# Fourth seven-product step in two branch units, with the on-chip scratch pools re-stacked to hold its sums, and later first-unit A21 copies

A Trainium2 kernel in Tile, reviewed for correctness before it was run.

## The reference

~~~python
import jax, jax.numpy as jnp
from jax import lax
import numpy as np
D_MODEL = 4096
BATCH = 1
SEQ = 256
DEPTH = 1
N_BRANCHES = 2
POOL_WIDTH = D_MODEL // 2
CONV_WIDTH = D_MODEL // 2
POOL_WINDOWS = (2, 4, 8, 16)
N_POOL_GROUPS = len(POOL_WINDOWS)
POOL_GROUP_DIM = POOL_WIDTH // N_POOL_GROUPS
CONV_K = 3
NORM_EPS = 1e-6
SPLIT_SIZES = (POOL_WIDTH, POOL_WIDTH, CONV_WIDTH, CONV_WIDTH, CONV_WIDTH, CONV_WIDTH,
               N_BRANCHES * D_MODEL)
PROJ_WIDTH = sum(SPLIT_SIZES)
SPLIT_POINTS = tuple(int(v) for v in np.cumsum(SPLIT_SIZES)[:-1])
kernel_name = "hybrid_pool_shortconv_gated_merge"
def rmsnorm(x, w):
    xf = x.astype(jnp.float32)
    y = xf * lax.rsqrt(jnp.mean(xf * xf, axis=-1, keepdims=True) + NORM_EPS)
    return (y * w.astype(jnp.float32)).astype(x.dtype)
def causal_multiscale_pool(u, pool_w, pool_scale):
    b, s, _ = u.shape
    ug = u.reshape(b, s, N_POOL_GROUPS, POOL_GROUP_DIM).astype(jnp.float32)
    cs = lax.cumsum(ug, axis=1)
    cs_pad = jnp.concatenate([jnp.zeros((b, 1, N_POOL_GROUPS, POOL_GROUP_DIM), jnp.float32), cs], axis=1)
    t1 = jnp.arange(1, s + 1, dtype=jnp.float32)
    pooled = []
    for g, w in enumerate(POOL_WINDOWS):
        upper = cs_pad[:, 1:, g]
        lower = jnp.concatenate([jnp.zeros((b, w - 1, POOL_GROUP_DIM), jnp.float32),
                                 cs_pad[:, : s + 1 - w, g]], axis=1)
        count = jnp.minimum(t1, jnp.float32(w))[None, :, None]
        pooled.append((upper - lower) / count - ug[:, :, g])
    pooled = jnp.stack(pooled, axis=2).astype(u.dtype)
    mixed = jnp.einsum('bsgc,gcd->bsgd', pooled, pool_w)
    return mixed.reshape(b, s, POOL_WIDTH) * pool_scale
def causal_gated_shortconv(u, b_gate, c_gate, conv_w, conv_b):
    s = u.shape[1]
    v = c_gate * u
    vpad = jnp.pad(v, ((0, 0), (CONV_K - 1, 0), (0, 0)))
    y = conv_b + sum(conv_w[k] * vpad[:, k:k + s] for k in range(CONV_K))
    return b_gate * y
def setup_inputs(seed: int = 0) -> dict:
    key = jax.random.key(seed)
    ks = jax.random.split(key, 11)
    d = D_MODEL
    x = jax.random.normal(ks[0], (BATCH, SEQ, d), jnp.float32)
    norm_w = 1.0 + 0.02 * jax.random.normal(ks[1], (DEPTH, d), jnp.float32)
    w_in = jax.random.normal(ks[2], (DEPTH, d, PROJ_WIDTH), jnp.float32) * d ** -0.5
    pool_w = jax.random.normal(ks[3], (DEPTH, N_POOL_GROUPS, POOL_GROUP_DIM, POOL_GROUP_DIM), jnp.float32) * POOL_GROUP_DIM ** -0.5
    pool_scale = 1.0 + 0.1 * jax.random.normal(ks[4], (DEPTH, POOL_WIDTH), jnp.float32)
    conv_w = jax.random.normal(ks[5], (DEPTH, CONV_K, CONV_WIDTH), jnp.float32) * CONV_K ** -0.5
    conv_b = 0.02 * jax.random.normal(ks[6], (DEPTH, CONV_WIDTH), jnp.float32)
    gate_b = 0.02 * jax.random.normal(ks[7], (DEPTH, N_BRANCHES, d), jnp.float32)
    w_branch = jax.random.normal(ks[8], (DEPTH, N_BRANCHES, POOL_WIDTH, d), jnp.float32) * POOL_WIDTH ** -0.5
    w_out = jax.random.normal(ks[9], (DEPTH, d, d), jnp.float32) * d ** -0.5
    final_norm_w = 1.0 + 0.02 * jax.random.normal(ks[10], (d,), jnp.float32)
    return {"x": x, "norm_w": norm_w, "w_in": w_in, "pool_w": pool_w,
            "pool_scale": pool_scale, "conv_w": conv_w, "conv_b": conv_b,
            "gate_b": gate_b, "w_branch": w_branch, "w_out": w_out,
            "final_norm_w": final_norm_w}
def reference(x, norm_w, w_in, pool_w, pool_scale, conv_w, conv_b, gate_b, w_branch, w_out, final_norm_w):
    b, s, d = x.shape
    for l in range(DEPTH):
        h = rmsnorm(x, norm_w[l])
        proj = jnp.einsum('bsd,de->bse', h, w_in[l])
        u_p, z_p, u_c, b_c, c_c, z_c, g_logit = jnp.split(proj, SPLIT_POINTS, axis=-1)
        y_pool = causal_multiscale_pool(u_p, pool_w[l], pool_scale[l]) * jax.nn.silu(z_p)
        y_conv = causal_gated_shortconv(u_c, b_c, c_c, conv_w[l], conv_b[l]) * jax.nn.silu(z_c)
        ys = jnp.stack([y_pool, y_conv], axis=2)
        br = jnp.einsum('bsnc,ncd->bsnd', ys, w_branch[l])
        gates = jax.nn.sigmoid(g_logit.reshape(b, s, N_BRANCHES, d) + gate_b[l])
        merged = jnp.sum(gates * br, axis=2)
        x = x + jnp.einsum('bsd,de->bse', merged, w_out[l])
    return rmsnorm(x, final_norm_w)
_drawn_inputs = setup_inputs
def setup_inputs(seed=0):
    import zlib
    import numpy as np
    out = dict(_drawn_inputs(seed))
    spreads = {}
    factors = {'norm_w': 3.857, 'conv_b': 40.237, 'gate_b': 8.0, 'final_norm_w': 8.125, 'pool_scale': 8.0}
    for name, (base, spread) in spreads.items():
        noise = np.random.default_rng([zlib.crc32(name.encode()), seed]).standard_normal(out[name].shape)
        drawn = base * np.exp(spread * noise) if base else spread * noise
        out[name] = __import__('jax').numpy.asarray(drawn.astype(out[name].dtype))
    for name, factor in factors.items():
        out[name] = (out[name] * factor).astype(out[name].dtype)
    return out
~~~

## The kernel before

This version passed the check below.

Parts that the change does not touch are left out, as marked.

~~~python
from collections import deque
from contextlib import ExitStack
import concourse.bass as bass
import concourse.tile as tile
from concourse import mybir
from concourse._compat import with_exitstack
from concourse.masks import make_identity
F32 = mybir.dt.float32
F32R = mybir.dt.float32r
BF16 = mybir.dt.bfloat16
AF = mybir.ActivationFunctionType
ALU = mybir.AluOpType
P = 128
T = 256
D = 4096
HALF = D // 2
NU = 1024
NH = 512
EPS = 1e-6
WINDOWS = (2, 4, 8, 16)
KB = 256
ND, NS, NB = 8, 6, 2
CELLS = 26
NRAW = 4
NSUM = 5
EARLY = 3
AHEAD = 4
TICK = 6
WARM = 23
TAIL = 3
FIRST = (0, 1, 8, 2, 9, 3, 10, 11, 4, 12, 13, 5, 14, 6, 15, 7)
OPENED = 12
EIGHT3 = "PPPSPSSPSPSPSPSS"
NINE = "PSPSPSPSSPSPSSPS"
TEN_B = ("PSPSSPSSP", "SSPSSPS")
TEN_P = "PSPSSPSSSPSSPSSP"
HOST = "PPBPPMMPSSSPSSSPSSS"
SEVEN4 = "PPPPSPSPSPSPSSPS"
EIGHT4 = "PPPPSPSPSSPSSPSS"
TEN = "PSPSSPSSPSSPSSPS"
OUT3 = "PSPSSPSPSSPSSPPP"
B0 = "PPPPSPSP"
B1 = "PSPSPSPP"
B1_FIRST = "PPSPSPSP"
B0_FOUR = "PPPSSPSS"
@with_exitstack
def hybrid_block(ctx: ExitStack, tc: tile.TileContext, x, xc, prm, rows_in, w_in, pool_w, w_branch, w_out, out):
    nc = tc.nc
    xf, of = x[0], out[0]
    gate_b, final_w = rows_in[0:2], rows_in[2]
    pin = tc.keep_in_program_order
    def act(dst, src, func=AF.Copy, **kw):
        return pin(nc.scalar.activation(dst, src, func, **kw))
    def tt(dst, a, b, op):
        return pin(nc.vector.tensor_tensor(out=dst, in0=a, in1=b, op=op))
    def mul(dst, a, b):
        return tt(dst, a, b, ALU.mult)
    def add(dst, a, b):
        return tt(dst, a, b, ALU.add)
    def sub(dst, a, b):
        return tt(dst, a, b, ALU.subtract)
    def stt(dst, a, s, b, op0, op1, **kw):
        return pin(nc.vector.scalar_tensor_tensor(out=dst, in0=a, scalar=s, in1=b, op0=op0, op1=op1, **kw))
    def load(dst, src):
        return pin(nc.sync.dma_start(dst, src))
    def feed(dst, src):
        return pin(nc.scalar.dma_start(dst, src))
    def move(dst, src):
        return pin(nc.scalar.dma_start(dst, src))
    def aside(dst, src):
        return pin(nc.gpsimd.dma_start(dst, src))
    def gather(dst, src):
        return pin(nc.gpsimd.dma_start(dst, src, accum_op=ALU.add))
    const = ctx.enter_context(tc.tile_pool(name="const", bufs=1))
    upper = ctx.enter_context(tc.tile_pool(name="upper", bufs=1, side="right"))
    PSUM = bass.MemoryType.PSUM
    psum = ctx.enter_context(tc.tile_pool(name="psum", bufs=1, space=PSUM))
    dram = ctx.enter_context(tc.tile_pool(name="dram", bufs=1, space=bass.MemoryType.DRAM))
    def sb(name, shape, dt=F32):
        return upper.tile(shape, dt, name=name)
    def blocks(name, shape, dt=F32):
        return const.tile(shape, dt, name=name)
# ... lines 83 to 85 left out
    E = blocks("E", [P, 2, NU])
    J = blocks("J", [P, 4, NH])
    ident = blocks("ident", [P, P])
    raw = sb("raw", [P, 3 * NRAW + NSUM, NH])
    parts = sb("parts", [P, 3, NH])
    sa = sb("sa", [P, 8, P])
    Y = sb("Y", [P, 2, NU])
    par = sb("par", [P, 112])
    rin = sb("rin", [P, 3])
    rout = sb("rout", [P, 2])
    ssq = sb("ssq", [P, 2, 4])
    ossq = sb("ossq", [P, 2, 5])
    sb("back", [P, 64])
    PE_ = [[psum.tile([P, NH], F32, name=f"sums{t}{n}") for n in range(2)] for t in range(2)]
    PF = [psum.tile([P, NH], F32, name=f"shared{i}") for i in range(4)]
    gates_d = dram.tile([2, 4, P, 2, NU], F32, name="gates_d")
    g_d = dram.tile([2, P, 2, NU], F32, name="g_d")
    side_d = dram.tile([2, P, 2, 4, P], F32R, name="side_d")
    y_d = dram.tile([2, 2, P, 4, 2, T], F32, name="y_d")
    m_d = dram.tile([4, P, 4, 2, T], F32, name="m_d")
    o_d = dram.tile([3, P, 2, NU], F32, name="o_d")
# ... lines 107 to 113 left out
    def scale_col(b):
        return par[:, 96 + b:97 + b]
    opening = ExitStack()
    ctx.enter_context(opening)
    op = opening.enter_context(tc.tile_pool(name="opening", bufs=1))
    extra = op.tile([P, NS, 2, P], F32R, name="extra")
    bands_open = ExitStack()
    ctx.enter_context(bands_open)
    band_pool = {}
    Q3, Q5, Q6, Q7, A12, A22, A11, A21 = range(8)
    LAST = ("s", NS + NB - 1)
    side = {}
    last_pair = {}
    apart = {}
    def open_last(dt):
        stack = ExitStack()
        ctx.enter_context(stack)
        pool = stack.enter_context(tc.tile_pool(name="last", bufs=1, side="right"))
        last_pair.update(stack=stack, tile=pool.tile([P, 8 * KB], dt, name="last_pair"))
    open_last(F32R)
    def place(region):
        kind, i = region
        if kind == "p":
# ... lines 137 to 148 left out
    class Operand:
        def __init__(self, kind, region):
            self.o, room = place(region)
            n = 4 if kind == "P" else room
# ... lines 153 to 336 left out
    EB = [("E", t, n) for t in range(2) for n in range(2)]
    FB = [("F", t, n) for t in range(2) for n in range(2)]
# ... lines 339 to 374 left out
    CORNER = {("F", 1, 1): 0, ("F", 0, 1): 1, ("F", 0, 0): 2, ("F", 1, 0): 3}
# ... lines 376 to 388 left out
    def combine(u):
        d = u.dst
        if u.s:
            corner_sums(u)
            assert u.cornered
            q = J.rearrange("p (n t) c -> p t n c", n=2)
            d4 = d.rearrange("p t (n c) -> p t n c", n=2)
            if u.late:
                for t, n in ((0, 2), (1, 1)):
                    queue.extend(gap(n) + [lambda t=t: gather(d4[:, t], q[:, t])])
            elif u.scaled:
                for t in range(2):
# ... lines 401 to 403 left out
        u.flags["base"] = True
        hush[0] = now[0] + {"b0_0": 0, "b0_3": 8}.get(u.name, HUSH if u.late else 0)
        quiet[0] = now[0] + QUIET
        if u.urgent:
            u.urgent()
    def corners(d):
# ... lines 410 to 413 left out
        add(q(1, 1), q(1, 0), shared(2))
        sub(d[:, :, 0:NH], shared(1).rearrange("p (o n) -> p o n", o=1).to_broadcast([P, 2, NH]),
            d[:, 1].rearrange("p (n c) -> p n c", n=2))
    def transposes(src, done):
        items = []
        for j in range(4):
            def f(j=j):
# ... lines 421 to 425 left out
                done(j)
            items.append(f)
        return items
    def pairs(items):
        return [lambda a=a, b=b: (a(), b()) for a, b in zip(items[::2], items[1::2])]
    def put(dst, src):
        for k in range(2):
            move(dst[:, :, 1 - k], src.rearrange("p (q k) t -> p q k t", k=2)[:, :, k])
    def chan(tile_):
        return tile_.rearrange("p a n -> p (a n)").rearrange("p (b t) -> p b t", t=T)
    def bankview(j):
        return shared(j).rearrange("p (b t) -> p b t", t=T)
    def gap(n):
        return [None] * n
    units, resident = [], [ND - 2]
    x_regions = [("p", i) for i in range(ND)] + [("s", i) for i in range(NS + NB)]
    def make_ops(kinds):
        return [Operand(k, r) for k, r in kinds]
    x_ops = make_ops([("P" if r[0] == "p" else "S", r) for r in x_regions])
    y_ops = [make_ops([("P", r) for r in (("p", 0), ("p", 1), ("p", 2), ("e", 0))] +
                      [("S", r) for r in (("t", 0), ("t", 1), ("s", 0), ("s", 1))]),
             make_ops([("P", r) for r in (("p", 7), ("q", 0), ("q", 1), ("q", 2), ("q", 3))] +
                      [("S", ("u", i)) for i in (2, 0, 1)])]
    m_ops = make_ops([("P" if r[0] == "p" else "S", r) for r in x_regions])
    def sequence(text, np_, total, both):
        text = [c for c in text if c in "PS"]
        ns = text.count("S")
        assert len(text) == total
        ss = list(range(np_, np_ + ns))
        ps = list(range(np_)) + list(range(np_ + ns, total))
        assert total - np_ - ns <= both
        return [(c, (ss if c == "S" else ps).pop(0)) for c in text]
    def seq_x(text):
        if text is FIRST:
            return [("P", i) for i in FIRST]
        if text is TEN_B:
            ss = list(range(ND, 13)) + [ND - 1] + list(range(13, 16)) + [ND - 2]
            ps = list(range(ND - 2))
            return [(c, (ss if c == "S" else ps).pop(0)) for c in "".join(text)]
        text = [c for c in text if c in "PS"]
        ns = text.count("S")
        if ns > NS + NB:
            ss = list(range(ND, 16)) + [resident[0]]
            if ns > NS + NB + 1:
                resident[0] = 2 * ND - 3 - resident[0]
                ss = [ss[-1]] + ss[:-1] + [resident[0]]
            ps = [i for i in range(ND) if i not in ss]
            return [(c, (ss if c == "S" else ps).pop(0)) for c in text]
        return sequence(text, ND, ND + NS + NB, NB)
    def seq_y(text):
        return sequence(text, 8 - text.count("S"), 8, 0)
    def in_unit(name, col, epi, text, **kw):
        units.append(Unit(name, lambda i: w_in[col // NU, i], seq_x(text), x_ops, epi, scaled=True, **kw))
        units[-1].text = text
        return units[-1]
    def side_load(i):
        aside(side["tile"], side_d[i - ND + 2])
    def side_items(a, b):
        def fetch(i):
            return lambda: move(sa[:, 4:].rearrange("p o c -> p (o c)"), xc[i])
        def made(i):
            def scaled():
                for k in range(2):
                    v = sa[:, 6 - 2 * k:8 - 2 * k]
                    act(v, v, scale=norm_col(2 * i + k))
            def high():
                st = next(s for s in steps[16:] if s.op is x_ops[a] and s.kind == "S")
                assert i == a or state["now"] > steps.index(st)
                act(side["tile"][:, 0], sa[:, 0:4])
            return [scaled, None, lambda: sums_s(sa)] + gap(3) + [
                high, None, lambda: sub(side["tile"][:, 1], sa[:, 0:4], side["tile"][:, 0].bitcast(F32))]
        def keep(i):
            return lambda: aside(side_d[i - ND + 2], side["tile"])
        return [fetch(a)] + gap(7) + made(a) + [fetch(b)] + gap(3) + [keep(a)] + gap(3) + made(b) + gap(4) + [keep(b)]
    def silu_y(late):
        def silu(t):
            act(Y[:, t], Y[:, t], AF.Silu, **(dict(scale=rin[:, t:t + 1]) if late else {}))
        return gap(15 if late else 3) + [lambda: silu(0), None, lambda: silu(1)]
    def rescale(d):
        return gap(14) + [lambda: act(d[:, 0], d[:, 0], scale=rin[:, 0:1]), None,
                          lambda: act(d[:, 1], d[:, 1], scale=rin[:, 1:2])]
    def conv_units(c, first):
        base = 2 * HALF + c * NU
        def b_epi(u):
            def product(t):
                stt(E[:, t], E[:, t], rin[:, t:t + 1], Y[:, t], ALU.mult, ALU.mult)
            return gap(15) + [lambda: product(0), None, lambda: product(1)] + gap(5) + [lambda: move(g_d[c], E)]
        def c_epi(u):
            def inner(j):
# ... lines 515 to 519 left out
            def taps(j):
# ... lines 521 to 525 left out
                for s in (1, 2):
                    for i in range(2):
                        b = 2 * j + i
                        kb = 8 * c + b
                        stt(y[:, b, s:], v[:, i, 0:T - s], tap_col(2 - s, kb), y[:, b, s:], ALU.mult, ALU.add)
            items = gap(2) + [lambda: move(Y, g_d[c])] + gap(6) + pairs(transposes(E, inner)) + gap(1) + pairs(transposes(Y, outer))
            for j, n in enumerate((0, 0, 3, 3)):
                items += gap(n) + [lambda j=j: taps(j)]
            def whole(i):
                b = slice(2 * i, 2 * i + 2)
                mul(chan(E)[:, b], chan(J)[:, b], chan(Y)[:, b])
            for j in range(4):
                items += gap(2) + [lambda j=j: whole(j)]
            return items + gap(5) + [lambda: put(y_d[1, c], chan(E))]
        u = in_unit(f"cz{c}", base + 3 * HALF, lambda u: silu_y(u.late) + gap(4) + (side_items(ND - 1, ND - 2) if first else band_items(0)),
                    FIRST if first else EIGHT4, dst=Y)
        u.late = not first
# ... lines 543 to 546 left out
    def pool_units(c):
        u = in_unit(f"pz{c}", HALF + c * NU, lambda u: silu_y(True), HOST if c else EIGHT4, dst=Y)
        u.late = True
        in_unit(f"pu{c}", c * NU, lambda u: gap(1) + band_items(1) if c == 0 else [], TEN_P).urgent = lambda: None
    def band_items(c):
        if c == 0:
            pool = bands_open.enter_context(tc.tile_pool(name="bands", bufs=1))
            band_pool.update(bands=pool.tile([P, 2, T], F32R, name="bands"),
                             edge=pool.tile([P, 2, P], F32R, name="edge"),
                             cnt=pool.tile([P, 2], F32, name="cnt"),
                             ic=pool.tile([P, 16], F32, name="ic"))
# ... lines 558 to 582 left out
        def finished():
            for g in range(2):
# ... lines 585 to 587 left out
                pin(nc.vector.tensor_copy(bands[:, g, P:T], q[:, P:T]))
        return [trailing] + gap(8) + [counts, leading] + gap(4 * (2 - c)) + [finished]
    def band_sums(st):
        c = st.band
# ... lines 592 to 611 left out
    def mix(st):
# ... lines 613 to 624 left out
        if g == 1:
            c = st.c
            def copy(j):
                for i in range(2):
                    b = 2 * j + i
                    act(chan(E)[:, b], bankview(j)[:, i], scale=scale_col(8 * c + b))
            queue.extend(gap(3) + transposes(Y, copy) + gap(5) + [lambda: put(y_d[0, c], chan(E))])
    def gate_unit(n, c):
        first, final = (n, c) == (0, 0), (n, c) == (1, 0)
        def epi(u):
# ... lines 635 to 637 left out
            def gate(t):
                act((spare() if final else d)[:, t], d[:, t], AF.Sigmoid)
            items = (rescale(d) if u.late else gap(1)) + [lambda: bias(0), None, None, lambda: bias(1)] + gap(12) + [
                lambda: gate(0), None, lambda: gate(1)]
            return items if first or final else items + gap(5) + [lambda: move(gates_d[n, c], E)]
        text = HOST if first else EIGHT3 if final else TEN
        u = in_unit(f"g{n}_{c}", 6 * HALF + n * D + c * NU, epi, text, dst=Y if first else E)
        u.late = not final
    def spare():
        return last_pair["tile"].rearrange("p (a n) -> p a n", a=2)
    def branch_unit(n, c):
        def epi(u):
            if n == 0:
                if c:
                    return gap(4) + [lambda: move(spare(), gates_d[1, c])] + gap(8) + [lambda: mul(Y, E, Y)]
                return gap(12) + [lambda: mul(Y, E, Y)]
            turned = spare() if c < 3 else Y
            def gated():
                mul(E, E, spare())
                if c == 3:
                    last_pair["stack"].close()
                    open_last(F32R)
                    last_pair["again"] = True
            def copy(j):
                act(chan(turned)[:, 2 * j:2 * j + 2], bankview(j))
            def stored():
                put(m_d[c], chan(turned))
                merged[c] = now[0] + (STORED if c == 3 else 2 * STORED)
            return gap(2) + [gated, None, lambda: add(E, E, Y), None,
                ] + gap(4) + pairs(transposes(E, copy)) + [
                    lambda: c < 3 and move(Y, gates_d[0, c + 1])] + gap(4) + [stored]
        text = (B1 if c else B1_FIRST) if n else (B0, B0_FOUR, B0_FOUR, B0_FOUR)[c]
        u = Unit(f"b{n}_{c}", lambda i: w_branch[n, c, i], seq_y(text), y_ops[n], epi)
        u.late = n == 0
        if not u.late:
            u.urgent, u.lead = (lambda: None), 3
        units.append(u)
    merged = {}
    def out_unit(c):
        cs = slice(c * NU, (c + 1) * NU)
        def start():
            move(Y[:, 0], final_w[None, cs].to_broadcast([P, NU]))
        def epi(u):
            def row(t):
                gather(E[:, t], xrows[:, t, cs])
            def square(t):
                act(Y[:, 1], E[:, t], AF.Square, accum_out=ossq[:, t, c:c + 1])
            return gap(6) + [lambda: row(0), None, lambda: row(1)] + gap(3) + [start] + gap(11) + [
                lambda: square(0), None, lambda: square(1),
                lambda: mul(E, E, Y[:, 0:1].to_broadcast([P, 2, NU]))] + gap(4) + [lambda: move(o_d[c], E)]
        text = (SEVEN4, NINE, NINE, OUT3)[c]
        u = Unit(f"o{c}", lambda i: w_out[c, i], seq_x(text), m_ops, epi, before=start if c == 3 else None)
        u.late = c < 3
        units.append(u)
    def sums_s(st):
        add(st[:, Q5], st[:, A21], st[:, A22])
        sub(st[:, Q6], st[:, Q5], st[:, A11])
        sub(st[:, Q7], st[:, A21], st[:, A11])
        sub(st[:, Q3], st[:, A12], st[:, Q6])
    def copy(dst, src):
        return pin(nc.vector.tensor_copy(dst, src))
    def x_fill(o, st):
        sums_s(st)
        copy(o.view[:, 0], st[:, 0:o.n])
        sub(o.view[:, 1], st[:, 0:o.n], o.view[:, 0].bitcast(F32))
        o.ready = True
    class Fill:
        def __init__(self, o, src, free, ready):
            self.o, self.free, self.ready, self.src = o, free, ready, src
            self.at = self.st = None
            self.phase = self.due = 0
            self.four = None
        def fetch(self, st):
            self.at, self.st = now[0], st
            move(st.rearrange("p o c -> p (o c)"), self.src)
        def advance(self, force):
            o, q = self.o, self.st
            n = o.n - 4 if o.kind == "S" else 0
            if self.phase == 0 and n:
                used = [f.four for f in fills if f.phase and f.o.kind == "S"]
                self.four = next((q for q in fours if not any(q is u for u in used)), None)
                if self.four is None:
                    return False
            four = self.four
            if not force and (now[0] < self.due or (self.phase != 1 and now[0] < quiet[0])):
                return False
            if self.phase == 0 and o.kind == "S":
                add(four[:, Q5], q[:, A21 - 4], q[:, A22 - 4])
                sub(four[:, Q6], four[:, Q5], q[:, A11 - 4])
                sub(four[:, Q7], q[:, A21 - 4], q[:, A11 - 4])
                sub(four[:, Q3], q[:, A12 - 4], four[:, Q6])
                self.phase, self.due = 1, now[0] + 4
            elif self.phase < 2:
# ... lines 731 to 736 left out
            else:
                if n:
                    sub(o.view[:, 1, 0:4], four, o.view[:, 0, 0:4].bitcast(F32))
                    sub(o.view[:, 1, 4:], q[:, 0:n], o.view[:, 0, 4:].bitcast(F32))
                else:
                    sub(o.view[:, 1], q, o.view[:, 0].bitcast(F32))
                o.ready = True
                fills.remove(self)
                rested[id(self.st)] = now[0] + REST
            return True
    stages, fours = [sa[:, 4:8]], [sa[:, 0:4]]
    fills = deque()
    now, quiet, hush = [0], [0], [0]
    LANDING, STORED, QUIET, HUSH, REST = 8, 7, 5, 20, 5
    rested = {}
    def pop_fill(force=None):
        now[0] += 1
        for f in list(fills):
            if f.at is not None and f.free() and (now[0] >= f.at + LANDING or f.o is force):
                if f.advance(f.o is force):
# ... lines 757 to 779 left out
    def insert(u, c, owner):
        ms = [Step(owner, "M", pool_w[2 * c + g], g=g, c=c) for g in range(2)]
        main = list(u.main)
        u.steps = [Step(owner, "B", band=c) if k == "B" else ms.pop(0) if k == "M" else main.pop(0)
                   for k in u.text]
        at = u.text.rindex("M")
        for g, kind in enumerate("PS"):
            st, cs = u.steps[at + 1 + g], slice(g * NH, (g + 1) * NH)
            assert st.kind == kind
            for t in range(2):
                st.mid.append((None, lambda g=g: owner.flags.get(f"mixed{g}"), lambda _, g=g, t=t, cs=cs: mul(
                    Y[:, t, cs], shared(2 * g + t), Y[:, t, cs])))
    names = {u.name: u for u in units}
    insert(names["pz1"], 0, names["pu0"])
    insert(names["g0_0"], 1, names["pu1"])
    steps = [s for u in units for s in u.steps]
    last = units[-1]
    assert all(s.kind == "P" for s in last.steps[-TAIL:])
    tail = last.steps[-TAIL:]
    for o in x_ops + y_ops[0] + y_ops[1] + m_ops:
        o.left = sum(1 for s in steps if s.op is o)
    def freed(o):
        if o.region == LAST:
            return lambda: "again" in last_pair
        return lambda: all(p.left == 0 for p in o.prev)
    warm = op.tile([P, 2 * P], BF16, name="warm")
    pin(nc.vector.memset(warm, 0.0))
# ... lines 807 to 810 left out
    def rstd_of(q, r, name):
        a = q.shape[1]
        m = sb(f"{name}_m", [P, a])
        s = sb(f"{name}_s", [P, a])
        pin(nc.vector.tensor_reduce(out=m, in_=q, axis=mybir.AxisListType.X, op=ALU.add))
        pin(nc.vector.tensor_scalar(out=m, in0=m, scalar1=1.0 / D, scalar2=EPS, op0=ALU.mult, op1=ALU.add))
# ... lines 817 to 823 left out
    def square(c):
        q = E
        act(q[:, 0], q[:, 0], AF.Square, accum_out=ssq[:, 0, c:c + 1])
        stt(q[:, 1], q[:, 1], 1.0, q[:, 1], ALU.mult, ALU.mult, accum_out=ssq[:, 1, c:c + 1])
    first_order = FIRST
    xt = Y.rearrange("p a n -> p (a n)").rearrange("p (s o c) -> p s o c", s=4, c=P)
    def fetch_x(j):
        q, src = xt[:, j % 4].rearrange("p o c -> p (o c)"), xc[first_order[j]]
        if j:
            load(q, src)
        else:
            load(q[:, 0:2 * P], src[:, 0:2 * P])
            feed(q[:, 2 * P:], src[:, 2 * P:])
    staged = [j for j in range(16) if x_ops[first_order[j]].kind == "S"]
    def x_low(j, k):
        i, s = first_order[j], slice(2 - 2 * k, 4 - 2 * k)
        o = x_ops[i]
        stt(o.view[:, 1, s], xt[:, j % 4, s], norm_col(2 * i + k), o.view[:, 0, s].bitcast(F32),
            ALU.mult, ALU.subtract)
    def x_direct(j):
        i = first_order[j]
        o, q = x_ops[i], xt[:, j % 4]
        for k in (1, 0):
            s = slice(2 - 2 * k, 4 - 2 * k)
            act(o.view[:, 0, s], q[:, s], scale=norm_col(2 * i + k))
        if j:
            for k in (1, 0):
                x_low(j, k)
        o.ready = True
    def x_scale(j):
        i = first_order[j]
        q = xt[:, j % 4]
        for k in range(2):
            act(sa[:, 6 - 2 * k:8 - 2 * k], q[:, 2 - 2 * k:4 - 2 * k], scale=norm_col(2 * i + k))
    def x_sums(j):
        o = x_ops[first_order[j]]
        x_fill(o, sa)
        if o.n == 7:
            e = extra[:, o.region[1]]
            copy(e[:, 0], sa[:, A21])
            sub(e[:, 1], sa[:, A21], e[:, 0].bitcast(F32))
    def item(fn, *args):
        return (None, None, lambda _: fn(*args))
    def before(i, fn, *args):
        steps[i].pre.append(item(fn, *args))
    for j in range(16):
        if j in staged:
            steps[j - 1].mid += [item(x_scale, j), item(x_sums, j)]
        else:
            before(j, x_direct, j)
    for c in range(4):
        before(4 + 3 * c, fetch_rows, c)
        before(6 + 3 * c, square, c)
    def root():
        rstd_of(ssq, rin[:, 0:2], "rin")
        pin(nc.vector.tensor_scalar(out=rin[:, 2:3], in0=rin[:, 1:2], scalar1=-1.0, scalar2=None, op0=ALU.mult))
    steps[15].mid.append(item(root))
    loaded = [s for s in steps if s.src is not None]
    for i, s in enumerate(loaded):
        s.load_index = i
    state = dict(limit=0, nl=0, corners=0, mm=0, now=0)
    work = deque()
    def lay(i, items):
        work.extend((i, size, guard, fn) for size, guard, fn in items)
    def done(i):
        steps[i].prepared = True
    for i, s in enumerate(steps):
        lay(i, s.pre + s.first() + s.rest() + [(None, None, lambda _, i=i: done(i))])
    queue = deque()
    def issue_corner(s):
        i = s.load_index
        c = 3 * NRAW + i % NSUM
        r = raw[:, c]
        load(r, s.src[:, 3 * NH:])
        if s.kind == "S":
            gather(r, s.src[:, 2 * NH:3 * NH])
# ... lines 900 to 913 left out
    def pump():
        while True:
            moved = False
            nc_ = state["corners"]
            ahead = EARLY if nc_ < 16 else NSUM
            if 2 <= nc_ < len(loaded) and (nc_ < ahead or loaded[nc_ - ahead].summed):
                issue_corner(loaded[nc_])
                state["corners"] += 1
                moved = True
            nl = state["nl"]
            ahead = EARLY if nl < 16 else NRAW
            if nl < len(loaded) and (nl < ahead or loaded[nl - ahead].prepared):
                issue_load(loaded[nl])
                state["nl"] += 1
                if nl < 2:
                    state["corners"] += 1
                moved = True
            if work and work[0][0] <= state["limit"]:
                i, size, guard, fn = work[0]
                ready = steps[i].src is None or (steps[i].raw is not None and steps[i].corner is not None)
                if ready and (guard is None or guard()):
                    block = rg.alloc(size) if size else True
                    if block is not None:
# ... lines 937 to 941 left out
    def flush():
        while queue:
            f = queue.popleft()
            if f:
                f()
    def tick():
        if queue:
            f = queue.popleft()
            if f:
                f()
        pop_fill()
    def multiply(u, st, group):
        b, mm, release = group
        ps = bank_of(b)
        for lhs, rhs in mm:
            n = u.seen.get(b, 0)
            pin(nc.tensor.matmul(ps, lhs, rhs, start=n == 0, stop=n == u.total[b] - 1))
            u.seen[b] = n + 1
        for part in release:
            rg.release(part)
        state["mm"] += len(mm)
    def after_group(u, b, st, hold=False):
        if u is not last:
            if b in u.total and u.closed([b]) and b not in u.flags:
                u.flags[b] = True
                if b[0] == "E":
                    evacuate(u, b[1], b[2])
                else:
                    u.pending.append(b)
        if u.s and u is not last:
            corner_sums(u)
        while state["mm"] >= TICK:
            state["mm"] -= TICK
            tick()
        state["limit"] = state["now"] + min(AHEAD, state["now"] + 1)
        if u.urgent and st is u.steps[-1]:
            state["limit"] = state["now"] + u.lead
        if not hold:
# ... lines 980 to 983 left out
    def room(o):
        return range(o.o, o.o + place(o.region)[1] * KB, KB) if o.region[0] != "e" else ()
    holders = {c: o for o in x_ops for c in room(o)}
    for ops in (y_ops[0], y_ops[1], m_ops):
        for o in ops:
            o.prev = [holders[c] for c in room(o) if c in holders]
        for o in ops:
            holders.update((c, o) for c in room(o))
    def queue_fills():
        for n in range(2):
            for i in [s.op for s in names[f"b{n}_0"].main]:
                j = y_ops[n].index(i)
                fills.append(Fill(i, y_d[n, j // 4][:, j % 4].rearrange("p k t -> p (k t)"), freed(i),
                                  lambda: True))
        for o in [s.op for s in names["o0"].main]:
            j = m_ops.index(o)
            c = j // 4
            fills.append(Fill(o, m_d[c][:, j % 4].rearrange("p k t -> p (k t)"), freed(o),
                              lambda c=c: c in merged and now[0] >= merged[c]))
    def run_step(u, st):
        if st.kind in "BM":
            (band_sums if st.kind == "B" else mix)(st)
            state["mm"] += 10 if st.kind == "B" else 24
            after_group(u, None, st)
            return
        while not st.op.ready:
            pop_fill(st.op)
        gs = st.groups()
        for i, g in enumerate(gs):
            multiply(u, st, g)
            if i == len(gs) - 1:
                st.op.left -= 1
            after_group(u, g[0], st, st is u.steps[-1] and st.kind == "P" and 3 <= i < len(gs) - 1)
    def open_side():
        stack = ExitStack()
        ctx.enter_context(stack)
        pool = stack.enter_context(tc.tile_pool(name="side", bufs=1))
        side.update(stack=stack, tile=pool.tile([P, 2, 4, P], F32R, name="side"))
    for u in units:
        if u.name == "b0_0":
            last_pair["stack"].close()
            open_last(F32)
        if u is names["b1_3"]:
            lone.close()
            lone = ExitStack()
            ctx.enter_context(lone)
            pool = lone.enter_context(tc.tile_pool(name="lone", bufs=1))
            fours.append(pool.tile([P, 4, P], F32, name="sd"))
            stages.append(pool.tile([P, 4, P], F32, name="se"))
        if u is names["o1"]:
            assert not fills
            lone.close()
            more.close()
            open_side()
            j, items = ND - 1, list(queue)
            queue.clear()
            sides = (gap(HUSH) + [lambda: move(sa[:, 4:].rearrange("p o c -> p (o c)"),
                                                   m_d[j // 4][:, j % 4].rearrange("p k t -> p (k t)"))] + gap(8) + [
                lambda: sums_s(sa), None, None, lambda: act(side["tile"][:, 0], sa[:, 0:4]), None,
                lambda: sub(side["tile"][:, 1], sa[:, 0:4], side["tile"][:, 0].bitcast(F32))])
            items += gap(len(sides) - len(items))
            sides += gap(len(items) - len(sides))
            queue.extend([lambda a=a, b=b: (a and a(), b and b()) for a, b in zip(items, sides)])
        if u is names["g0_1"]:
            bands_open.close()
        if u is last_x:
            side["stack"].close()
            more = ExitStack()
            ctx.enter_context(more)
            pool = more.enter_context(tc.tile_pool(name="more", bufs=1))
            stages.extend(pool.tile([P, 4, P], F32, name=name) for name in ("sb", "sc"))
            lone = ExitStack()
            ctx.enter_context(lone)
            apart["tile"] = lone.enter_context(tc.tile_pool(name="lone", bufs=1)).tile([P, 8 * P], F32R, name="apart")
            queue_fills()
        if u is last:
            break
        for st in u.steps:
            assert st.prepared, (u.name, st.kind)
            if u is names["b0_3"] and st is u.steps[-1]:
                quiet[0] = now[0] + QUIET
            run_step(u, st)
            if u.text in (TEN, TEN_P) and st is next(q for q in u.main if q.kind == "S"):
                side_load(2 * ND - 3 - x_ops.index(st.op))
            state["now"] += 1
            if state["now"] == OPENED:
                opening.close()
                open_side()
            pump()
            if u.before and st is u.steps[len(u.steps) * 3 // 4]:
                flush()
                u.before()
        flush()
        combine(u)
        queue.extend(u.epi(u))
        pump()
    parked = {}
    def unpark(c):
        parked[c] = raw[:, 4 * c:4 * c + 4].rearrange("p (t n) c -> p t (n c)", t=2)
        load(parked[c], o_d[c])
    lead = last.steps[:-TAIL]
    combined = False
    for st in lead:
        assert st.prepared, (last.name, st.kind)
        run_step(last, st)
        state["now"] += 1
        pump()
        if st is lead[-4]:
            flush()
            last.before()
            rest = J.rearrange("p (t n) c -> p t (n c)", t=2)
            move(rest, xrows[:, :, 3 * NU:])
        if not combined and last.closed(FB):
            combined = True
            flush()
            corners(E)
            root_ = sb("root", [P, 1])
            queue.extend([None] * 4 + [lambda: add(E, E, rest), lambda: act(root_, rin[:, 0:1], AF.Sqrt)])
    flush()
    for c in range(3):
        unpark(c)
    def finish_half(t, n):
        cs = slice(n * NH, (n + 1) * NH)
        add(E[:, t, cs], PE_[t][n], E[:, t, cs])
        act(sa[:, 4 * n:4 * n + 4].rearrange("p o c -> p (o c)"), E[:, t, cs], AF.Square,
            accum_out=ossq[:, t, 3 + n:4 + n])
        mul(rest[:, t, cs], E[:, t, cs], Y[:, 0, cs])
    known = sb("known", [P, 2, 4])
    def partial(t):
        b, h = known[:, t, 0:1], known[:, t, 1:2]
# ... lines 1114 to 1145 left out
def kernel(**inputs):
# ... lines 1147 to 1171 left out
    for name, a in data.items():
        a = _np.ascontiguousarray(a)
        arrays[f"in_{name}_dram"] = a
        args.append(nc.dram_tensor(f"in_{name}_dram", a.shape, _mybir.dt.from_np(a.dtype), kind="ExternalInput").ap())
    args.append(nc.dram_tensor("out_0_dram", (1, 256, 4096), _mybir.dt.float32, kind="ExternalOutput").ap())
# ... lines 1177 to 1181 left out
~~~

## The change

The units b1_1 and b1_2 gain a fourth seven-product step, so each issues fewer matmuls. The extra step uses operand 4 of `y_ops[1]`, which is stored as a four-block P operand. Its four block sums are built once during b0_1 in a `side` tile that takes the place of the two extra staging tiles until b0_3, when staging is reopened for the output fills. Separately, the A21 copies that the first unit needs move from the preceding step's preparation into the step that uses them, shortening the vector work ahead of that step.

~~~diff
--- before.py
+++ after.py
@@ -41,8 +41,9 @@
 OUT3 = "PSPSSPSPSSPSSPPP"
 B0 = "PPPPSPSP"
 B1 = "PSPSPSPP"
 B1_FIRST = "PPSPSPSP"
+B1_FOUR = "PSPSSPSP"
 B0_FOUR = "PPPSSPSS"
 @with_exitstack
 def hybrid_block(ctx: ExitStack, tc: tile.TileContext, x, xc, prm, rows_in, w_in, pool_w, w_branch, w_out, out):
     nc = tc.nc
@@ -472,8 +473,11 @@
             ps = [i for i in range(ND) if i not in ss]
             return [(c, (ss if c == "S" else ps).pop(0)) for c in text]
         return sequence(text, ND, ND + NS + NB, NB)
     def seq_y(text):
+        if text is B1_FOUR:
+            ss, ps = [5, 6, 7, 4], list(range(4))
+            return [(c, (ss if c == "S" else ps).pop(0)) for c in text]
         return sequence(text, 8 - text.count("S"), 8, 0)
     def in_unit(name, col, epi, text, **kw):
         units.append(Unit(name, lambda i: w_in[col // NU, i], seq_x(text), x_ops, epi, scaled=True, **kw))
         units[-1].text = text
@@ -665,9 +669,9 @@
                 merged[c] = now[0] + (STORED if c == 3 else 2 * STORED)
             return gap(2) + [gated, None, lambda: add(E, E, Y), None,
                 ] + gap(4) + pairs(transposes(E, copy)) + [
                     lambda: c < 3 and move(Y, gates_d[0, c + 1])] + gap(4) + [stored]
-        text = (B1 if c else B1_FIRST) if n else (B0, B0_FOUR, B0_FOUR, B0_FOUR)[c]
+        text = (B1_FIRST, B1_FOUR, B1_FOUR, B1)[c] if n else (B0, B0_FOUR, B0_FOUR, B0_FOUR)[c]
         u = Unit(f"b{n}_{c}", lambda i: w_branch[n, c, i], seq_y(text), y_ops[n], epi)
         u.late = n == 0
         if not u.late:
             u.urgent, u.lead = (lambda: None), 3
@@ -857,19 +861,22 @@
             act(sa[:, 6 - 2 * k:8 - 2 * k], q[:, 2 - 2 * k:4 - 2 * k], scale=norm_col(2 * i + k))
     def x_sums(j):
         o = x_ops[first_order[j]]
         x_fill(o, sa)
-        if o.n == 7:
-            e = extra[:, o.region[1]]
-            copy(e[:, 0], sa[:, A21])
-            sub(e[:, 1], sa[:, A21], e[:, 0].bitcast(F32))
+    def x_extra(j):
+        o = x_ops[first_order[j]]
+        e = extra[:, o.region[1]]
+        copy(e[:, 0], sa[:, A21])
+        sub(e[:, 1], sa[:, A21], e[:, 0].bitcast(F32))
     def item(fn, *args):
         return (None, None, lambda _: fn(*args))
     def before(i, fn, *args):
         steps[i].pre.append(item(fn, *args))
     for j in range(16):
         if j in staged:
             steps[j - 1].mid += [item(x_scale, j), item(x_sums, j)]
+            if x_ops[first_order[j]].n == 7:
+                steps[j].mid.append(item(x_extra, j))
         else:
             before(j, x_direct, j)
     for c in range(4):
         before(4 + 3 * c, fetch_rows, c)
@@ -1013,8 +1020,15 @@
             multiply(u, st, g)
             if i == len(gs) - 1:
                 st.op.left -= 1
             after_group(u, g[0], st, st is u.steps[-1] and st.kind == "P" and 3 <= i < len(gs) - 1)
+    def open_more():
+        nonlocal more
+        more = ExitStack()
+        ctx.enter_context(more)
+        pool = more.enter_context(tc.tile_pool(name="more", bufs=1))
+        stages.extend(pool.tile([P, 4, P], F32, name=name) for name in ("sb", "sc"))
+    more = None
     def open_side():
         stack = ExitStack()
         ctx.enter_context(stack)
         pool = stack.enter_context(tc.tile_pool(name="side", bufs=1))
@@ -1022,18 +1036,36 @@
     for u in units:
         if u.name == "b0_0":
             last_pair["stack"].close()
             open_last(F32)
+        if u is names["b0_1"]:
+            assert all(f.at is None for f in fills)
+            more.close()
+            del stages[1:]
+            open_side()
+            items = list(queue)
+            queue.clear()
+            sides = gap(4) + [lambda: move(sa[:, 4:].rearrange("p o c -> p (o c)"),
+                                           y_d[1, 1][:, 0].rearrange("p k t -> p (k t)"))] + gap(9) + [
+                lambda: sums_s(sa)] + gap(3) + [lambda: act(side["tile"][:, 0], sa[:, 0:4]), None,
+                lambda: sub(side["tile"][:, 1], sa[:, 0:4], side["tile"][:, 0].bitcast(F32))]
+            items += gap(len(sides) - len(items))
+            sides += gap(len(items) - len(sides))
+            queue.extend([lambda a=a, b=b: (a and a(), b and b()) for a, b in zip(items, sides)])
+        if u is names["b0_3"]:
+            side["stack"].close()
+            open_more()
         if u is names["b1_3"]:
+            assert all(f.at is None for f in fills)
+            more.close()
             lone.close()
-            lone = ExitStack()
-            ctx.enter_context(lone)
-            pool = lone.enter_context(tc.tile_pool(name="lone", bufs=1))
+            del stages[1:]
+            open_more()
+            pool = more.enter_context(tc.tile_pool(name="lone", bufs=1))
             fours.append(pool.tile([P, 4, P], F32, name="sd"))
             stages.append(pool.tile([P, 4, P], F32, name="se"))
         if u is names["o1"]:
             assert not fills
-            lone.close()
             more.close()
             open_side()
             j, items = ND - 1, list(queue)
             queue.clear()
@@ -1047,15 +1079,12 @@
         if u is names["g0_1"]:
             bands_open.close()
         if u is last_x:
             side["stack"].close()
-            more = ExitStack()
-            ctx.enter_context(more)
-            pool = more.enter_context(tc.tile_pool(name="more", bufs=1))
-            stages.extend(pool.tile([P, 4, P], F32, name=name) for name in ("sb", "sc"))
             lone = ExitStack()
             ctx.enter_context(lone)
             apart["tile"] = lone.enter_context(tc.tile_pool(name="lone", bufs=1)).tile([P, 8 * P], F32R, name="apart")
+            open_more()
             queue_fills()
         if u is last:
             break
         for st in u.steps:
~~~

## The check

The check is the build for the chip, then a run in the instruction-level simulator with its race detector on. The run must end, and the outputs must be finite and agree with the reference within bounds. The ways it can end:

A. it passes
B. a data race: two accesses to the same memory (SBUF, PSUM or DRAM) that nothing orders, a PSUM bank conflict among them
C. a semaphore race: a wait that different increments can meet, or an increment or clear that is not ordered with a wait and can change what the wait sees
D. deadlock or hang: instructions wait on each other for ever, whether the build finds the cycle, the simulator stops, or the run times out
E. NaN or inf turns up in an output or on the way
F. wrong values: finite, but they differ from the reference by more than the check allows
G. a read of memory that was never written or still holds another tile's data, or an access out of bounds
H. the build refuses the kernel: no space, an operand or instruction that the hardware rules do not allow, or a check of the builder such as low-precision accumulation
I. the chip stops the program with an error

## The review, before the run

**Step list.** `B1_FOUR = "PSPSSPSP"` has four P and four S. With `ss = [5, 6, 7, 4]` and `ps = list(range(4))`, the order is P0 S5 P1 S6 S7 P2 S4 P3, so every operand appears once. No other text equals this string, so the `is` test is sound. Operand 4 is P kind and already filled, because b1_0 uses it as P. The text ends in "SP" like `B1_FIRST` and holds "SS" like `B0_FOUR`, so ring and bank patterns are familiar.

**Side tile contents.** `Fill` maps operand j to `y_d[n, j // 4][:, j % 4]`. For j = 4 that is `y_d[1, 1][:, 0]`, the slice the new code moves. The sums, rounded high part and `sub` low part repeat the o1 recipe. How a Step selects `side["tile"]` is in omitted lines; it already works for P operands from both x and m.

**Timing of sa.** The sides list has 21 entries and starts with b0_1. Leftovers are emitted by `flush()` before b1_1. The competing user of `sa[:, 4:]` is an m fill. It needs `now[0] >= merged[0]`, and `stored` is about the 18th item of b1_0's epilogue and adds 2·STORED = 14. That is about tick 32, after the side work. Even an overlap in time would be ordered by Tile's tracking, since all these are emitted accesses.

**Pools.** The stack is lone then more, more is replaced by side at b0_1, and side by more at b0_3. At b1_3 both close and more reopens, with the new lone entered on the same ExitStack. Each closing is last-in first-out. Sizes match: `side` is 2·4·128·4 = 4096 bytes, sb plus sc is 4096, apart is 4096, sd plus se is 4096. Peak space is unchanged. The last side read is in b1_2, before the close at b0_3. A reopened tile waits for the old accessors, all emitted earlier, so no cycle appears.

**Assertion at b0_1.** Both y groups have been consumed by b0_0 and b1_0, so their fills are removed. No m fill can be ready, since `merged` is still empty. It holds.

**Assertion at b1_3.** This deserves the least trust. More now closes there, so no m fill may be in flight. b0_3 has about 4·24 + 4·21 = 180 matmuls, or 30 ticks at TICK = 6, assuming three passes per product.
- With m0 already waiting in sa, m1 and m2 can be fetched at the start of b0_3, and all three finish by about tick 16.
- m3 can enter sa near tick 13 and finish near 24, before the last step's quiet at about 26, provided its region is freed by t0.
- Next in order is m8, which needs `merged[2]`, ready near tick 32, just past the end.

In-order fetching therefore leaves nothing in flight. If the omitted part of `pop_fill` may skip m8 and fetch m4 or m5, the assertion stops the build. The margin is narrow and rests on hidden lines.

**x_extra.** It reads `sa[:, A21]`, which the next `x_scale` overwrites. For adjacent staged j = 6 and 7, the loop appends `x_extra(6)` to `steps[6].mid` before it adds `x_scale(7)`. The other pairs keep that order. Step j's preparation is complete before `run_step`, by `assert st.prepared`, so the matmuls reading `extra` follow its writes. The last seven-block operand is at j = 10, and `opening.close()` comes at now = 12.

**Scoping.** `nonlocal more` binds to `more = None` in the enclosing function; `stages` is mutated in place. `assert not fills` at o1 is unchanged.

**Numerics.** One more Winograd-type step in two units matches the four that b0 already uses. Rounding grows only slightly.

**PSUM.** The per-bank totals still drive start and stop. The PSUM page says the first matmul of a group resets the accumulate bits; `start=n == 0` still provides that.

Chances: A 0.68, B 0.03, C 0.01, D 0.04, E 0.01, F 0.05, G 0.04, H 0.13, I 0.01.
Forecast: A.

## The result

The version passed the check. It also gave the right result on a Trainium2 chip.

## Which parts matter

Each of these was run through the same check:

- the change without its part at lines 1026 to 1035 (from `if u is names["b1_3"]:`) of the kernel before: was refused by the build ("AssertionError: lone != more for left, this means pools weren't popped in proper stack order, maybe a pool wasn't released /   line 1189, in kernel: hybrid_block(tc, *args)")
- the change without its part at lines 1051 to 1058 (from `more = ExitStack()`) of the kernel before: was refused by the build ("AssertionError: more != lone for left, this means pools weren't popped in proper stack order, maybe a pool wasn't released /   line 1210, in kernel: hybrid_block(tc, *args)")

## Why

The version passed the check and gave the right result on a chip. The riskiest places, in order:

**Pool stack.** At `last_x` the new code enters `lone` first and then calls `open_more()`, so `more` is on top. From there:
- `b0_1` closes `more` and opens `side` in its place.
- `b0_3` closes `side` and reopens `more`.
- `b1_3` closes `more` and then `lone`, reopens `more`, and puts the second `lone` pool on the same stack: `pool = more.enter_context(tc.tile_pool(name="lone", bufs=1))`. The single `more.close()` at `o1` therefore releases `lone` and then `more`.

Two runs decide this. With the old order kept at `last_x`, the build refuses with "more != lone for left", as expected when `b0_1` closes `more` under `lone`.

Without the part at 1026 to 1035, it refuses with "lone != more for left". The line numbers in the messages (1189 and 1210, against 29 lines added net by the whole change) fit a part that is the whole hunk (18 lines net), the `b0_1` and `b0_3` blocks included. The old `lone.close()` at `b1_3` then meets `more` on top. That refusal says nothing about what `b1_1` would have read without the side sums.

**Fills in flight.** A fill that has fetched holds a stage, and if that stage is `sb` or `sc`, `more.close()` would close its pool while the fill still uses it. `assert all(f.at is None for f in fills)` guards `b0_1` and `b1_3`. A finished fill leaves through `fills.remove(self)`, so it does not trip the test; a fill still in flight on `sa` would trip it too. The build finished, so both asserts held. At `b0_1` nothing of `m_d` can have been fetched, because `merged` is still empty. At `b1_3` the margin in ticks is not measured.

**`sa` during `b0_1`.** The side list has 21 entries: four gaps, the move into `sa[:, 4:]` as the fifth, and the last `sub` as the twenty-first. After `del stages[1:]`, `sa` is also the only stage for fills. An m fill waits for `merged[0]`, which `stored` sets as item 18 of `b1_0`'s epilogue in the same queue, to `now[0]` plus 2 × 7 = 14. The side work ends at most three items later, or at once under `flush()`, which does not call `pop_fill`, where the printed code advances `now[0]`. A fetch emitted between the move and `sums_s(sa)` would have given the sums of another block, hence wrong values (not run).

**The `side` tile.** Operand 4 of `y_ops[1]` is the P operand on `("q", 3)`, and its fill reads `y_d[1, 1][:, 0]`, the slice that the side move reads. `flush()` at the end of `b0_1` emits all writes before `b1_1`. The last `B1_FOUR` unit, `b1_2`, is emitted before the close at `b0_3`. Using the text for `b1_3` too would have read a closed tile (not run).

**`x_extra`.** It reads `sa[:, A21]`, which is slot 7, and `x_scale` rewrites slots 4 to 7. Staged trips 6 and 7 are adjacent, as are 9 and 10. At trip 6 the loop appends `x_extra(6)` to `steps[6].mid`; at trip 7 it adds `x_scale(7)` behind it. `work` is emitted in that order, and `assert st.prepared` checks that it was emitted before the step's matmuls. The reverse order would have put the next operand's A21 into `extra` (not run).

**Steps and space.** `B1_FOUR` gives P0 S5 P1 S6 S7 P2 S4 P3, each operand once. `side` and the pair `sb`, `sc` are each 4096 bytes per partition, so the exchange needs no more room.

**Not settled:** the margin at the `b1_3` assert, the distance from the error bounds, and the parts of the change for which no run is shown.

## On a chip

This version also gave the right result on a Trainium2 chip, which agrees with the simulator's pass; repeated runs are not shown. The Trainium skill's page "VectorE: DVE Perf Modes" says that, under the default ordering mode, a Vector operation may read stale data from the one directly before it when no semaphore lies between. The copy and `sub` in `x_extra`, which pass `e[:, 0]` on, therefore need the wait that the tile framework generates.

## The review in hindsight

The forecast was right. The deciding step was the pool trace: "lone then more, more is replaced by side at b0_1, and side by more at b0_3", with "Each closing is last-in first-out". Both runs with a part left out failed on exactly that order. The check of the append order for trips 6 and 7 in `x_extra` was also done on the code and was needed.

One sentence does not support its conclusion: "Even an overlap in time would be ordered by Tile's tracking, since all these are emitted accesses." Tracking keeps conflicting accesses in the order of emission; it does not keep two uses of one tile from being interleaved. A fill's fetch emitted between the side move and `sums_s(sa)` would be perfectly ordered and still give the sums of the wrong block. What protects `sa` is the delay the review had just counted, 14 ticks after item 18 against a side list of 21 items, and the argument should have rested on that alone.

The review trusted the `b1_3` assert least. It held, but the review's tick figures there are estimates that the result does not confirm.

## What to carry to other kernels

When scratch pools are exchanged in the middle of a kernel, write out the open stack at every open and close, and change all the places together: here restoring the old code in either of the two parts that were run separately was refused by the build. Where a pool that holds staging buffers is closed early, look for a test at the close that no transfer still owns one; here two asserts do that.
